# A change to a kernel

A Trainium2 kernel in raw Bass. Each change is traced through the code before it is run; then its result is given, and at the end why.

## The inputs

From the reference program:

~~~python
D_MODEL = 1024
BATCH = 1
SEQ = 2048
DEPTH = 1
DEC_BATCH = 1
DEC_SEQ = 32
PAST_LEN = 256
CHUNK = 64
N_META = 16
META_PAD = (-N_META) % CHUNK
HEAD_DIM = 64
A_HEADS = D_MODEL // 128
A_KV_HEADS = A_HEADS // 4
A_GROUP = A_HEADS // A_KV_HEADS
WINDOW = 128
WIN_CHUNKS = WINDOW // CHUNK
B_HEADS = D_MODEL // 256
SB_BLOCK = 128
C_HEADS = D_MODEL // 256
C_DK = HEAD_DIM
C_DV = HEAD_DIM
CONV_W = 4
GDN_CHUNK = 64
D_A = A_HEADS * HEAD_DIM
D_KV_A = A_KV_HEADS * HEAD_DIM
D_B = B_HEADS * HEAD_DIM
D_C = C_HEADS * C_DV
D_MIX = D_A + D_B + D_C
C_CONV = C_HEADS * (2 * C_DK + C_DV)
N_IN = D_A + 2 * D_KV_A + 3 * D_B + C_CONV + 2 * C_HEADS + D_MIX
RMS_EPS = 1e-6
NEG = -1e30
kernel_name = "hybrid_stream_swa_sb_gdn_step"
_drawn_inputs = setup_inputs
def setup_inputs(seed: int = 0) -> dict:
    key = jax.random.key(seed)
    ks = jax.random.split(key, 20)
    f32 = jnp.float32
    win_rows = min(WINDOW, PAST_LEN)
    nrm = lambda k, shape, scale: scale * jax.random.normal(k, shape, f32)
    dt = jnp.exp(jax.random.uniform(ks[15], (DEPTH, C_HEADS), f32, math.log(1e-3), math.log(1e-1)))
    return {
        'x_prompt': nrm(ks[0], (BATCH, SEQ, D_MODEL), 1.0),
        'x_sample': nrm(ks[1], (DEC_BATCH, DEC_SEQ, D_MODEL), 1.0),
        'cache_a_k': nrm(ks[2], (DEPTH, DEC_BATCH, win_rows, A_KV_HEADS, HEAD_DIM), 1.0),
        'cache_a_v': nrm(ks[3], (DEPTH, DEC_BATCH, win_rows, A_KV_HEADS, HEAD_DIM), 1.0),
        'cache_b_k': nrm(ks[4], (DEPTH, DEC_BATCH, PAST_LEN, B_HEADS, HEAD_DIM), 1.0),
        'cache_b_v': nrm(ks[5], (DEPTH, DEC_BATCH, PAST_LEN, B_HEADS, HEAD_DIM), 1.0),
        'state_c_conv': nrm(ks[6], (DEPTH, DEC_BATCH, CONV_W - 1, C_CONV), 1.0),
        'state_c_ssm': nrm(ks[7], (DEPTH, DEC_BATCH, C_HEADS, C_DK, C_DV), 0.1),
        'meta_tokens': nrm(ks[8], (N_META, D_MODEL), 1.0),
        'norm_pre': 1.0 + nrm(ks[9], (DEPTH, D_MODEL), 0.02),
        'norm_post': 1.0 + nrm(ks[10], (DEPTH, D_MODEL), 0.02),
        'w_in': nrm(ks[11], (DEPTH, D_MODEL, N_IN), D_MODEL ** -0.5),
        'w_out': nrm(ks[12], (DEPTH, D_MIX, D_MODEL), D_MIX ** -0.5),
        'sinks_a': nrm(ks[13], (DEPTH, A_HEADS), 0.5),
        'conv_c': nrm(ks[14], (DEPTH, CONV_W, C_CONV), CONV_W ** -0.5),
        'a_log_c': jnp.log(jax.random.uniform(ks[16], (DEPTH, C_HEADS), f32, 1.0, 16.0)),
        'dt_bias_c': dt + jnp.log(-jnp.expm1(-dt)),
        'onorm_c': 1.0 + nrm(ks[17], (DEPTH, C_DV), 0.02),
    }
def setup_inputs(seed=0):
    import zlib
    import numpy as np
    out = dict(_drawn_inputs(seed))
    spreads = {}
    factors = {}
    for name, (base, spread) in spreads.items():
        noise = np.random.default_rng([zlib.crc32(name.encode()), seed]).standard_normal(out[name].shape)
        drawn = base * np.exp(spread * noise) if base else spread * noise
        out[name] = __import__('jax').numpy.asarray(drawn.astype(out[name].dtype))
    for name, factor in factors.items():
        out[name] = (out[name] * factor).astype(out[name].dtype)
    return out
~~~

## The kernel

This version passes the check below. Parts that the changes do not touch are left out, as marked.

~~~python
from contextlib import ExitStack
import numpy as np
# ... lines 3 to 8 stand in the diff
AX = mybir.AxisListType
P = 128
D = 1024
KT = D // P
SEQ, NMETA, NSAMP, PAST, WIN = 2048, 16, 32, 256, 128
CH = 64
HD = 64
PAD = CH - NMETA
ROW0 = CH
SROW = ROW0 + SEQ
TILES = -(-(SROW + NSAMP) // P)
T = TILES * P
LAST = TILES - 1
SP0 = SROW - LAST * P
AH, AKV, BH, CHD = 8, 2, 4, 4
AG = AH // AKV
QA, KA, VA, QB, KB, VB, XC = 0, 512, 640, 768, 1024, 1280, 1536
AB, ZZ = 2304, 2312
NIN = 3336
VAW, VBW, ABW = 128, 256, 8
RV = VAW + VBW + ABW
SCALE = HD ** -0.5
NEG = -1e30
# ... lines 32 to 37 stand in the diff
C_ONE = C_EPS + 1
NCF = C_EPS + 2
M_ID, M_DT, M_A0, M_A1, M_A, M_B, M_PAD = 0, 128, 256, 384, 640, 896, 1024
NCB = M_PAD + 128
def shape_constants():
    r = np.arange(P)
    same = r[:, None] // CH == r[None, :] // CH
# ... lines 45 to 67 left out
def stream_layer(nc, io):
    top = ExitStack()
    with top:
        top.enter_context(nc.allow_non_contiguous_dma(reason="short vectors turned onto the partitions"))
# ... lines 72 to 75 left out
        def sb(name, shape, dt=F32, st=top):
            return st.enter_context(nc.sbuf_tensor(fresh(name), shape, dt))
        def pb(name, shape, st):
            return st.enter_context(nc.psum_tensor(fresh(name), shape, F32))
        def sem(name, st):
            return nc.alloc_semaphore(name=fresh(name))
# ... lines 82 to 90 stand in the diff
        eps = cf[:, C_EPS:C_EPS + 1]
        one = cf[:, C_ONE:C_ONE + 1]
        w_in = io["w_in"][0].rearrange("(k p) n -> p k n", p=P)
        def wide(ap, n, axis=1):
# ... lines 95 to 97 left out
            return a.to_broadcast(shape)
        def norm_and_transpose():
            with ExitStack() as st:
# ... lines 101 to 107 left out
                wv_in, row_ready, row_kept = (sem(n, st) for n in ("wv_in", "row_ready", "row_kept"))
                consts_in, zeroed, masks_cast = sem("consts_in", st), sem("zeroed", st), sem("masks_cast", st)
                x_in = [sem(f"x_in{i}", st) for i in range(3)]
                sq_done, ln_done, rstd_done = (sem(n, st) for n in ("sq_done", "ln_done", "rstd_done"))
                scaled, turned, kept = (sem(n, st) for n in ("scaled", "turned", "kept"))
                xp = io["x_prompt"][0]
                tile_of = lambda n: (0, LAST)[n] if n < 2 else n - 1
                with nc.Block() as block:
# ... lines 116 to 142 left out
                    def _(act):
                        def step(n, slot, col, landed):
                            act.wait_ge(x_in[slot], landed)
                            act.activation(junk[:, :], xin[:, slot, :], ACT.Square, accum_out=ssq[:, col]).then_inc(sq_done, 1)
                            act.wait_ge(sq_done, n + 1)
                            act.activation(lnv[:, col], ssq[:, col], ACT.Ln, bias=eps, scale=1.0 / D).then_inc(ln_done, 1)
                            act.wait_ge(ln_done, n + 1)
                            act.activation(rstd[:, col], lnv[:, col], ACT.Exp, scale=-0.5).then_inc(rstd_done, 1)
# ... lines 151 to 183 left out
                    def _(pe):
                        def turn(n):
# ... lines 186 to 190 left out
                            last.then_inc(turned, 1)
                        def row(n):
# ... lines 193 to 196 left out
                            for k in range(KT):
                                last = pe.matmul(acc[:, n % 2, 0:RV], hT[:, k, m * P:(m + 1) * P], wv[:, k, :],
                                                 start=(k == 0), stop=(k == KT - 1))
# ... lines 200 to 202 left out
                        for n in range(TILES):
                            if n + 1 < TILES:
                                turn(n + 1)
                            if n == 0:
# ... lines 207 to 214 stand in the diff
                self.acc = pb("side_acc", [P, 2, 512], st)
                self.w_in_slot = [sem(f"side_w_in{i}", st) for i in range(2)]
                self.acc_ready, self.sig_ready, self.staged = (sem(n, st) for n in ("side_acc_ready", "side_sig_ready", "side_staged"))
                self.stored = [sem(f"side_stored{i}", st) for i in range(2)]
            def products(self, pe, first, count):
                for p in range(first, min(first + count, self.pieces)):
                    n, k = divmod(p, KT)
                    t, b = divmod(n, NBLK)
                    c0, width = BLOCKS[b]
# ... lines 224 to 230 left out
                    if k == KT - 1:
                        last.then_inc(self.acc_ready, 1)
            def keep(self, act, n):
                width = BLOCKS[n % NBLK][1]
                act.wait_ge(self.acc_ready, n + 1)
                if n >= 2:
                    act.wait_ge(self.stored[n % 2], 16 * (n // 2))
                if self.kind == "copy":
                    act.activation(self.stage[:, n % 2, 0:width], self.acc[:, n % 2, 0:width], ACT.Copy).then_inc(self.staged, 1)
                else:
                    act.activation(self.stage[:, n % 2, 0:width], self.acc[:, n % 2, 0:width], ACT.Sigmoid).then_inc(self.sig_ready, 1)
            def gate(self, dve, n):
                width = BLOCKS[n % NBLK][1]
                dve.wait_ge(self.sig_ready, n + 1)
                dve.tensor_tensor(self.stage[:, n % 2, 0:width], self.acc[:, n % 2, 0:width], self.stage[:, n % 2, 0:width],
# ... lines 246 to 252 stand in the diff
                        sp.dma_start(wslot[:, t % 2, :, at:at + width], w_in[:, :, c0:c0 + width]).then_inc(self.w_in_slot[t % 2], 32 // len(segs))
                        at += width
                load(0)
                load(1)
                for n in range(self.units):
# ... lines 258 to 264 stand in the diff
                    sp.wait_ge(self.stored[i], 16 * ((self.units + 1 - i) // 2))
        def conv_and_gates(cx):
            NC = 6
            with ExitStack() as st:
                y = sb("y", [P, 2, T], st=st)
                sq = sb("sq", [P, NBLK, 512], st=st)
                rn = sb("rn", [P, NBLK, 512], st=st)
# ... lines 272 to 287 left out
                with nc.Block() as block:
                    @block.sync
                    def _(sp):
                        def load(c):
                            if c >= 2:
                                sp.wait_ge(acc_ready, NBLK * (c - 1))
                            sp.dma_start(wslot[:, c % 2], w_in[:, :, XC + c * P:XC + (c + 1) * P]).then_inc(w_in_slot[c % 2], 16)
# ... lines 295 to 307 left out
                        rows = lambda name: io[name][0, 0].rearrange("t h d -> t (h d)")
# ... lines 309 to 411 left out
                    def _(dve):
# ... lines 413 to 457 left out
                        def norm(c):
                            for b, (c0, w) in enumerate(BLOCKS):
                                n = NBLK * c + b
                                dve.wait_ge(rn_done, n + 1)
                                r = reg[:, c, c0:c0 + w]
                                dve.scalar_tensor_tensor(out=r, in0=r, scalar=SCALE if c < 2 else 1.0, in1=rn[:, b, 0:w],
                                                         op0=ALU.mult, op1=ALU.mult).then_inc(normed, 1)
# ... lines 465 to 468 left out
        def delta_net(cx, side_tiles):
            with ExitStack() as st:
                tg = sb("tg", [P, 4, P], st=st)
                dec = sb("dec", [P, 4, P], st=st)
                at = sb("at", [P, 4, P], st=st)
# ... lines 474 to 485 left out
                onorm = sb("onorm", [P, HD], st=st)
                b_dr = pb("b_dr", [P, 4, P], st)
                b_kq = pb("b_kq", [P, 2, 2, 2, P], st)
                b_lv = b_kq[:, 0].rearrange("p a q i -> p (a q) i")
                b_lt = b_kq[:, 1].rearrange("p a q i -> p (a q) i")
                b_s = pb("b_s", [P, 2, 512], st)
# ... lines 492 to 498 stand in the diff
                         "onorm_in out_done o_part").split()
                (tg_ready, dec_ready, dec_done, rows_ready, v_kept, rows_kept, kq_ready, at_ready, qk_ready, kd_ready, level,
                 xt0_ready, x_turned, x_kept, y_ready, y_kept, z_ready, x_new, ks_ready, r_ready, vn_ready, vn_kept,
                 ds_ready, state_ready, o_ready, o_sum, o_squared, o_rss, o_ln, o_rstd, o_scaled, o_normed, ot_ready, ot_kept,
                 onorm_in, out_done, o_part) = (sem(n, st) for n in names)
                lvl = lambda l: cf[:, C_LVL + l * P:C_LVL + (l + 1) * P]
# ... lines 505 to 511 stand in the diff
                    return S[:, 1] if c == 2 * TILES - 1 else S[:, 0]
                with nc.Block() as block:
                    @block.sync
                    def _(sp):
                        side.transfers(sp)
                    @block.gpsimd
                    def _(pool):
                        def triangle_gates(m):
                            if m:
                                pool.wait_ge(dec_ready, m)
                            pool.tensor_tensor(tg[:, :, :], wide(cf[:, C_TRI:C_TRI + P], 4),
                                               cx["g"][:, m, :].unsqueeze(2).to_broadcast([P, 4, P]), ALU.mult).then_inc(tg_ready, 1)
                        pool.dma_start(onorm[:, :], io["onorm_c"].to_broadcast([P, HD])).then_inc(onorm_in, 16)
# ... lines 525 to 553 left out
                    def _(pe):
# ... lines 555 to 560 left out
                        def rows(m):
                            pe.wait_ge(dec_done, 4 * m + 4)
                            for a in range(4):
                                last = pe.transpose(b_dr[:, a, :], reg[:, 2 + a, cols(m)], ident)
                            last.then_inc(rows_ready, 1)
# ... lines 566 to 811 left out
        def key_rows(dve_src, n_tiles, first_tile, outs):
            with ExitStack() as st:
                kr = sb("kr", [P, 4, len(dve_src) * P], st=st)
                bank = pb("bank", [P, 4, 512], st)
                turned, kept = sem("turned", st), sem("kept", st)
                stored = [sem(f"stored{i}", st) for i in range(4)]
# ... lines 818 to 864 left out
        def window_attention():
            with ExitStack() as st:
# ... lines 867 to 881 left out
                spilled = [sem(f"spilled{b}", st) for b in range(NBLK)]
                qk_in = [sem(f"qk_in{b}", st) for b in range(NBLK)]
                vA = vrow
                units = [(m, j) for m in range(TILES + 1) for j in range(AKV)]
                N = len(units)
# ... lines 887 to 898 left out
                with nc.Block() as block:
# ... lines 900 to 911 left out
                    def _(pe):
# ... lines 913 to 915 left out
                        def scores(n):
# ... lines 917 to 924 left out
                            for a in range(0, AG, 2):
                                if m < TILES:
                                    at = M_A0 if m == 0 else (M_A1 if m == 1 else M_A)
# ... lines 928 to 996 left out
                    def _(dve):
# ... lines 998 to 1015 left out
                        def norm(n):
                            m, j = units[n]
                            R, K = rows_of(m), keys(m)
                            dve.wait_ge(sink_exp, n + 1)
                            dve.wait_ge(exp_done, AG * (n + 1))
                            dve.tensor_tensor(den[0:R, n % 2, :], den[0:R, n % 2, :], se[0:R, n % 2, :], ALU.add).then_inc(den_ready, 1)
                            dve.wait_ge(den_ready, n + 1)
                            dve.reciprocal(rd[0:R, n % 2, :], den[0:R, n % 2, :]).then_inc(recip_ready, 1)
                            dve.wait_ge(recip_ready, n + 1)
                            for g in range(AG):
                                x = pr[0:R, n % 2, g, 0:K]
                                dve.tensor_scalar(x, x, rd[0:R, n % 2, g:g + 1], None, ALU.mult).then_inc(normed, 1)
                        def keep(n):
# ... lines 1029 to 1033 left out
                            part = key_tiles(m, j)[-1][1]
                            if m == 0:
                                dve.memset(pt[:, n % 2, 1, :, :], 0.0).then_inc(pt_kept_dve, 1)
                            else:
                                dve.tensor_copy(pt[part, n % 2, 1, :, 0:R], b_pt[0:part.stop - part.start, 1, :, 0:R]).then_inc(pt_kept_dve, 1)
                        def keep_out(m):
                            dve.wait_ge(o_ready, 2 * m + 2)
                            q0, cnt = (SROW, NSAMP) if m == TILES else (m * P, SP0 if m == LAST else P)
                            dve.tensor_copy(reg[:, 0:AG, q0:q0 + cnt], b_o[:, m % 2, :, 0:cnt]).then_inc(o_kept, 1)
                        for n in range(N + 3):
                            if n < N:
                                bias(n)
                            if n < N:
                                norm(n)
                            if 1 <= n <= N:
                                keep(n - 1)
                            if n >= 3 and (n - 3) % 2:
# ... lines 1051 to 1056 stand in the diff
                vc = sb("vc", [P, 2, VBW], st=st)
                kcT = sb("kcT", [P, 2, PAST], st=st)
                keepb = sb("keepb", [P, 3, KC], st=st)
                beta = sb("beta", [P, 4, KC], st=st)
                prod = sb("prod", [P, 2, T + 1], st=st)
                wt = sb("wt", [P, 2, 4, P], st=st)
# ... lines 1063 to 1077 stand in the diff
                for m in range(TILES + 1):
                    for h in range(BH):
                        if m == TILES:
                            steps.append((m, h, 0, PAST + NSAMP, True, True))
# ... lines 1082 to 1085 left out
                N = len(steps)
# ... lines 1087 to 1101 left out
                def keep_weights(eng, s, copy):
# ... lines 1103 to 1110 left out
                    if len(full) == len(tiles_):
                        copy(wt[:, s % 2, 0:len(full), 0:R], b_w[:, s % 2, 0:len(full), 0:R]).then_inc(wt_kept, 1)
                    else:
                        copy(wt[:, s % 2, 0:len(full), 0:R], b_w[:, s % 2, 0:len(full), 0:R]).then_inc(part_kept, 1)
                        eng.wait_ge(part_kept, steps[s][1] + 1)
                        copy(wt[new, s % 2, len(full), 0:R], b_w[0:NSAMP, s % 2, len(full), 0:R]).then_inc(wt_kept, 1)
                with nc.Block() as block:
                    @block.sync
                    def _(sp):
                        for name, dst in (("cache_b_k", kc), ("cache_b_v", vc)):
                            sp.dma_start(dst[:, :, :], io[name][0, 0].rearrange("(t p) h d -> p t (h d)", p=P)).then_inc(cache_in, 16)
                        for b, (c0, w) in enumerate(BLOCKS):
                            sp.dma_start(mix[0:4, :, c0:c0 + w].rearrange("k p t -> p k t"), reg[:, 0:4, c0:c0 + w]).then_inc(spilled[b], 16)
                            sp.dma_start(reg[:, KS:KS + 2, c0:c0 + w], uT[7:9, :, c0:c0 + w].rearrange("k p t -> p k t")).then_inc(qk_in[b], 16)
# ... lines 1125 to 1130 stand in the diff
                        for a in range(2):
                            for t in range(2):
                                last = pe.transpose(b_w[:, 0, 2 * a + t, :], kc[:, t, a * P:(a + 1) * P], ident)
                        last.then_inc(turned, 1)
                        pe.wait_ge(kct_kept, 1)
                        def scores(s):
                            m, h, k0, nk, first, last_ = steps[s]
# ... lines 1138 to 1141 left out
                            if s >= 2:
                                pe.wait_ge(keep_ready, s - 1)
                                pe.wait_ge(beta_ready, s - 1)
# ... lines 1145 to 1170 left out
                        def values(s):
                            m, h, k0, nk, first, last_ = steps[s]
# ... lines 1173 to 1175 left out
                            pair = row // 2
# ... lines 1177 to 1192 left out
                    def _(act):
                        def sigmoids(s):
                            m, h, k0, nk, first, last_ = steps[s]
                            R = rows_of(m)
                            act.wait_ge(z_ready, s + 1)
                            if s >= 3:
                                act.wait_ge(prod_ready, s - 2)
                            act.activation(keepb[0:R, s % 3, 0:nk], b_z[0:R, s % 2, 0:nk], ACT.Sigmoid, scale=-SCALE).then_inc(keep_ready, 1)
                            if s >= 4:
                                act.wait_ge(wt_ready, s - 3)
                            act.activation(beta[0:R, s % 4, 0:nk], b_z[0:R, s % 2, 0:nk], ACT.Sigmoid, scale=SCALE).then_inc(beta_ready, 1)
                        def keep(s):
                            keep_weights(act, s, lambda o, i: act.activation(o, i, ACT.Copy))
                        for s in range(N + 4):
                            if s >= 4 and s % 2:
                                keep(s - 4)
                            if s < N:
                                sigmoids(s)
                                for n in side_units(s):
# ... lines 1212 to 1223 stand in the diff
                        dve.tensor_copy(kcT[:, :, :], b_w[:, 0, :, :].rearrange("p (a t) k -> p a (t k)", a=2)).then_inc(kct_kept, 1)
                        def scan(s):
                            m, h, k0, nk, first, last_ = steps[s]
                            R, row = rows_of(m), rowno[s]
                            if first:
                                if row >= 2:
                                    dve.wait_ge(w_ready, row_end[row - 2])
                                dve.memset(prod[0:R, row % 2, k0 + nk:k0 + nk + 1], 1.0).then_inc(one_ready, 1)
                                dve.wait_ge(one_ready, row + 1)
                            else:
                                dve.wait_ge(prod_ready, s)
                            dve.wait_ge(keep_ready, s + 1)
                            kv = keepb[0:R, s % 3, 0:nk][:, ::-1]
                            dve.tensor_tensor_scan(prod[0:R, row % 2, k0:k0 + nk][:, ::-1], kv, kv, prod[0:R, row % 2, k0 + nk:k0 + nk + 1],
                                                   ALU.mult, ALU.bypass).then_inc(prod_ready, 1)
                        def keep_out(pair):
                            m, a = pair // 2, pair % 2
                            q0, cnt = (SROW, NSAMP) if m == TILES else (m * P, SP0 if m == LAST else P)
                            dve.tensor_copy(reg[:, QS + a, q0:q0 + cnt], b_o[:, pair % 2, 0:cnt]).then_inc(o_kept, 1)
                        for s in range(N + 5):
                            if s >= 4 and s - 4 < N and s % 2 == 0:
                                keep_weights(dve, s - 4, lambda o, i: dve.tensor_copy(o, i))
                            if s < N:
                                scan(s)
                                for n in side_units(s):
                                    side.gate(dve, n)
                            if s >= 5:
                                e = s - 5
                                if steps[e][5] and steps[e][1] % 2:
# ... lines 1253 to 1398 stand in the diff
            with nc.cleanup_on_exit():
                work(*args, **kwargs)
        stage(norm_and_transpose)
        with ExitStack() as st:
            cx = {n: sb("cx_" + n, [P, TILES, 4], st=st) for n in ("g", "ngc", "beta", "eg", "neg_eg", "ekd")}
            cx["gl"] = sb("cx_gl", [P, TILES, 2, 2], st=st)
            cx["S"] = sb("cx_S", [P, 2, 2, HD], st=st)
# ... lines 1406 to 1416 stand in the diff
_OUTS = [("y_prompt", (1, SEQ, D)), ("y_sample", (1, NSAMP, D)),
         ("p_a_k", (1, 1, WIN, AKV, HD)), ("p_a_v", (1, 1, WIN, AKV, HD)),
         ("p_b_k", (1, 1, NMETA + SEQ, BH, HD)), ("p_b_v", (1, 1, NMETA + SEQ, BH, HD)),
         ("p_c_conv", (1, 1, 3, 768)), ("p_c_ssm", (1, 1, CHD, HD, HD)),
         ("s_a_k", (1, 1, WIN, AKV, HD)), ("s_a_v", (1, 1, WIN, AKV, HD)),
         ("s_b_k", (1, 1, NSAMP, BH, HD)), ("s_b_v", (1, 1, NSAMP, BH, HD)),
         ("s_c_conv", (1, 1, 3, 768)), ("s_c_ssm", (1, 1, CHD, HD, HD))]
def build(nc, arrays):
    io = {}
    for name, a in arrays.items():
        io[name] = nc.dram_tensor("in_" + name, a.shape, mybir.dt.from_np(a.dtype), kind="ExternalInput").ap()
    for name, shape in _OUTS:
        io[name] = nc.dram_tensor("out_" + name, shape, F32, kind="ExternalOutput").ap()
    for name, tiles in (("mix", KT), ("uT", 9), ("sz", KT)):
        io[name] = nc.dram_tensor(name + "_scratch", (tiles, P, T), F32, kind="Internal").ap()
# ... lines 1432 to 1441 left out
~~~

## The check

Each version is built for the chip and then run in the instruction-level simulator with its race detector on. The run must end, and the outputs must be finite and agree with the reference within bounds. A version can fail by a data race, a semaphore race, a deadlock, NaN or inf, wrong values, a read of memory that it has not written, or a refusal by the build. The simulator fills memory that was never written with NaN and refuses most reads of bytes that still belong to an earlier tile. The race detector takes semaphore waits and drains, with what follows from them, as order. Queue order serves between TensorE's matmuls and transposes, except in the row-tile case below; on another engine it does not order a compute instruction's write after an earlier compute instruction's read, whatever the distance. It also counts as data races, when nothing orders them, two engines on one PSUM bank and 32-partition quadrant, reads included; two matmuls from different row tiles of one tiling mode into one bank and quadrant; and two Pool instructions in which different Q7 cores both read or both write the same 16 partitions, the cores being counted from each operand's start partition. A wait on an engine's compute instruction covers its earlier compute instructions. Most reads of SBUF or PSUM bytes last written under another tensor's name are refused, padding included.

## Change 1, to the kernel above

~~~diff
--- before.py
+++ after.py
@@ -3,6 +3,7 @@
 import concourse.bass as bass
 from concourse import mybir
 F32 = mybir.dt.float32
+F32R = mybir.dt.float32r
 BF16 = mybir.dt.bfloat16
 ALU = mybir.AluOpType
 ACT = mybir.ActivationFunctionType
@@ -32,6 +33,7 @@
 LN_EXP = "natural_log_exp_and_others"
 BLOCKS = [(512 * b, min(512, T - 512 * b)) for b in range(-(-T // 512))]
 NBLK = len(BLOCKS)
+RAWZ = 3
 LEVELS = 6
 C_ID, C_TRI, C_BLK, C_LO, C_HI, C_LVL = 0, 128, 256, 384, 512, 640
 C_EPS = C_LVL + LEVELS * P
@@ -82,9 +84,10 @@
         cf = sb("cf", [P, NCF])
         cb = sb("cb", [P, NCB], BF16)
         hT = sb("hT", [P, KT, T])
-        reg = sb("reg", [P, 6, T])
-        vrow = sb("vrow", [P, TILES, RV])
-        wslot = sb("wslot", [P, 2, KT, P])
+        mixers = top.enter_context(ExitStack())
+        reg = sb("reg", [P, 6, T], st=mixers)
+        vrow = sb("vrow", [P, TILES, RV], st=mixers)
+        wslot = sb("wslot", [P, 2, KT, P], st=mixers)
         mix, uT, sz = io["mix"], io["uT"], io["sz"]
         ident = cf[:, C_ID:C_ID + P]
         identb = cb[:, M_ID:M_ID + P]
@@ -207,8 +210,8 @@
                                 pe.wait_ge(wv_in, 48)
                             row(n)
         class SideProjection:
-            def __init__(self, st, kind, tiles, scratch):
-                self.kind, self.tiles, self.scratch = kind, tiles, scratch
+            def __init__(self, st, kind, tiles):
+                self.kind, self.tiles = kind, tiles
                 self.units = NBLK * len(tiles)
                 self.pieces = KT * self.units
                 self.stage = sb("side_stage", [P, 2, 512], st=st)
@@ -246,7 +249,7 @@
                                   ALU.mult).then_inc(self.staged, 1)
             def transfers(self, sp):
                 def load(t):
-                    at, segs = 0, self.tiles[t]
+                    at, segs = 0, self.tiles[t][0]
                     if t >= 2:
                         sp.wait_ge(self.acc_ready, NBLK * (t - 1))
                     for c0, width in segs:
@@ -258,7 +261,7 @@
                     t, b = divmod(n, NBLK)
                     c0, width = BLOCKS[b]
                     sp.wait_ge(self.staged, n + 1)
-                    sp.dma_start(self.scratch[t][:, c0:c0 + width], self.stage[:, n % 2, 0:width]).then_inc(self.stored[n % 2], 16)
+                    sp.dma_start(self.tiles[t][1][:, c0:c0 + width], self.stage[:, n % 2, 0:width]).then_inc(self.stored[n % 2], 16)
                     if b == NBLK - 1 and t + 2 < len(self.tiles):
                         load(t + 2)
                 for i in range(2):
@@ -492,7 +495,7 @@
                 b_ds = b_s[:, 0, 4 * HD:6 * HD]
                 b_ot = b_s[:, 1, 4 * HD:8 * HD]
                 b_vn = pb("b_vn", [P, 2, 4, HD], st)
-                side = SideProjection(st, "copy", side_tiles, uT)
+                side = SideProjection(st, "copy", side_tiles)
                 names = ("tg_ready dec_ready dec_done rows_ready v_kept rows_kept kq_ready at_ready qk_ready kd_ready level "
                          "xt0_ready x_turned x_kept y_ready y_kept z_ready x_new ks_ready r_ready vn_ready vn_kept "
                          "ds_ready state_ready o_ready o_sum o_squared o_rss o_ln o_rstd o_scaled o_normed ot_ready ot_kept "
@@ -505,7 +508,7 @@
                 cols = lambda m: slice(m * P, (m + 1) * P)
                 NL = LEVELS - 1
                 S = cx["S"]
-                POINTS = [3, 1, 1, 1] + [2, 1, 1] * 4 + [1]
+                POINTS = [4, 2, 1, 1] + [2, 2, 1] * 4 + [1]
                 FIRST = [[m * sum(POINTS) + sum(POINTS[:p]) for p in range(len(POINTS))] for m in range(TILES)]
                 assert TILES * sum(POINTS) >= side.pieces
                 def state(c):
@@ -1051,6 +1054,7 @@
                                 keep_out((n - 3) // 2)
         def stick_breaking(side_tiles):
             KC = 512
+            TAIL = 16
             QS, KS = 0, 4
             with ExitStack() as st:
                 kc = sb("kc", [P, 2, VBW], st=st)
@@ -1063,15 +1067,15 @@
                 b_z = pb("b_z", [P, 2, KC], st)
                 b_w = pb("b_w", [P, 2, 4, P], st)
                 b_o = pb("b_o", [P, 2, 512], st)
-                side = SideProjection(st, "silu", side_tiles, sz)
+                side = SideProjection(st, "silu", side_tiles)
                 spilled = [sem(f"spilled{b}", st) for b in range(NBLK)]
                 qk_in = [sem(f"qk_in{b}", st) for b in range(NBLK)]
-                names = ("cache_in turned kct_kept z_ready keep_ready beta_ready one_ready prod_ready w_ready wt_ready wt_kept o_ready o_kept part_kept").split()
+                names = ("cache_in turned kct_kept z_ready keep_ready beta_ready one_ready prod_ready w_ready wt_ready wt_kept o_ready o_kept part_kept wo_in o_stored").split()
                 (cache_in, turned, kct_kept, z_ready, keep_ready, beta_ready, one_ready, prod_ready, w_ready, wt_ready, wt_kept, o_ready,
-                 o_kept, part_kept) = (sem(n, st) for n in names)
+                 o_kept, part_kept, wo_in, o_stored) = (sem(n, st) for n in names)
                 new = slice(SP0, SP0 + NSAMP)
                 def side_piece(s):
-                    return side.pieces * s // (N - 1)
+                    return side.pieces * min(s, N - TAIL) // (N - TAIL)
                 def side_units(s):
                     return range(side_piece(s) // KT, min(side_piece(s + 1) // KT, side.units))
                 steps = []
@@ -1125,6 +1129,13 @@
                             sp.wait_ge(spilled[b], 16)
                             sp.dma_start(reg[:, QS:QS + 2, c0:c0 + w], uT[5:7, :, c0:c0 + w].rearrange("k p t -> p k t")).then_inc(qk_in[b], 16)
                         side.transfers(sp)
+                        sp.wait_ge(side.acc_ready, side.units)
+                        wo = io["w_out"][0]
+                        for g in range(AG):
+                            for j in range(AKV):
+                                sp.dma_start(hT[j * CH:(j + 1) * CH, g, 0:D], wo[(j * AG + g) * HD:(j * AG + g + 1) * HD, :]).then_inc(wo_in, 16)
+                        sp.dma_start(hT[:, AG:KT, 0:D], wo[AH * HD:D, :].rearrange("(k p) n -> p k n", p=P)).then_inc(wo_in, 16)
+                        sp.wait_ge(wo_in, 16 * (AH + 1))
                     @block.tensor
                     def _(pe):
                         pe.wait_ge(cache_in, 32)
@@ -1212,12 +1223,20 @@
                                     side.keep(act, n)
                     @block.gpsimd
                     def _(pool):
+                        def store_outputs(b, tiles_done):
+                            c0, w = BLOCKS[b]
+                            pool.wait_ge(o_kept, 2 * tiles_done)
+                            pool.dma_start(mix[4:6, :, c0:c0 + w].rearrange("k p t -> p k t"), reg[:, QS:QS + 2, c0:c0 + w]).then_inc(o_stored, 16)
                         for s, (m, h, k0, nk, first, last_) in enumerate(steps):
+                            if first and h == 0 and m > 1 and m % 4 == 1:
+                                store_outputs(m // 4 - 1, m - 1)
                             R = rows_of(m)
                             pool.wait_ge(prod_ready, s + 1)
                             pool.wait_ge(beta_ready, s + 1)
                             w = beta[0:R, s % 4, 0:nk]
                             pool.tensor_tensor(w, w, prod[0:R, rowno[s] % 2, k0 + 1:k0 + nk + 1], ALU.mult).then_inc(w_ready, 1)
+                        store_outputs(NBLK - 1, TILES + 1)
+                        pool.wait_ge(o_stored, 16 * NBLK)
                     @block.vector
                     def _(dve):
                         dve.wait_ge(turned, 1)
@@ -1253,146 +1272,159 @@
                                     dve.wait_ge(o_ready, e + 1)
                                     keep_out(rowno[e] // 2)
         def output():
+            MIX0, Z0 = D, D + 3 * P
             with ExitStack() as st:
-                MIX0 = D
+                whi, wlo = (sb(n, [P, KT, D], F32R, st=st) for n in ("whi", "wlo"))
+                mhi, mlo = (sb(n, [P, 3, KT, P], F32R, st=st) for n in ("mhi", "mlo"))
+                zsig = sb("zsig", [P, 3, RAWZ, P], st=st)
                 gpost = sb("gpost", [P, D], st=st)
                 xres = sb("xres", [P, 3, D], st=st)
                 ssq, lnv, rstd = (sb(n, [P, 3], st=st) for n in ("ssq", "lnv", "rstd"))
                 yy = sb("yy", [P, 3, D], st=st)
                 b_y = pb("b_y", [P, 3, D], st)
-                wo_in = sem("wo_in", st)
-                mix_in = [sem(f"mix_in{i}", st) for i in range(3)]
-                spilled, gated = sem("spilled", st), sem("gated", st)
-                zin = sb("zin", [P, 3, KT, P], st=st)
-                x_in = [sem(f"x_in{i}", st) for i in range(3)]
-                y_out = [sem(f"y_out{i}", st) for i in range(3)]
-                y_ready, sq_done, ln_done, rstd_done, normed, summed = (sem(n, st) for n in
-                                                                      ("y_ready", "sq_done", "ln_done", "rstd_done", "normed", "summed"))
-                xp, wo = io["x_prompt"][0], io["w_out"][0]
-                yp = io["y_prompt"][0]
+                mix_in, x_in, y_out = ([sem(f"{n}{i}", st) for i in range(3)] for n in ("mix_in", "x_in", "y_out"))
+                names = "gpost_in w_hi w_lo z_sig z_gated gated m_hi m_lo y_ready sq_done ln_done rstd_done normed summed".split()
+                (gpost_in, w_hi, w_lo, z_sig, z_gated, gated, m_hi, m_lo, y_ready, sq_done, ln_done, rstd_done, normed,
+                 summed) = (sem(n, st) for n in names)
+                xp, yp = io["x_prompt"][0], io["y_prompt"][0]
+                LOOPS = (TILES - 8) // 3
+                mtile = lambda s: hT[:, :, MIX0 + s * P:MIX0 + (s + 1) * P]
+                ztile = lambda s, k: hT[:, 0:k, Z0 + s * P:Z0 + (s + 1) * P]
+                exact = lambda n: isinstance(n, int)
+                def rows(ap, n, base):
+                    return ap[bass.ds(n * P + base, P), :]
+                def steps(eng, step):
+                    def written_out(n):
+                        step(lambda d: (n + d, (n + d) % 3, (n + d) // 3), lambda d: n + d < TILES)
+                    for n in range(3):
+                        written_out(n)
+                    with eng.Fori(0, LOOPS) as i:
+                        for u in range(3):
+                            step(lambda d: (3 * i + (u + 3 + d), (u + d) % 3, i + (1 + (u + d) // 3)), lambda d: True)
+                    for n in range(3 * LOOPS + 3, TILES):
+                        written_out(n)
+                def reuse(eng, semaphore, n):
+                    if not exact(n) or n >= 3:
+                        eng.wait_ge(semaphore, n - 2)
                 with nc.Block() as block:
-                    def rows(ap, n, base):
-                        return ap[bass.ds(n * P + base, P), :]
                     @block.sync
                     def _(sp):
-                        for b, (c0, w) in enumerate(BLOCKS):
-                            sp.dma_start(mix[4:6, :, c0:c0 + w].rearrange("k p t -> p k t"), reg[:, 0:2, c0:c0 + w]).then_inc(spilled, 16)
-                        for g in range(AG):
-                            for j in range(AKV):
-                                sp.dma_start(hT[j * CH:(j + 1) * CH, g, 0:D], wo[(j * AG + g) * HD:(j * AG + g + 1) * HD, :]).then_inc(wo_in, 16)
-                        sp.dma_start(hT[:, AG:KT, 0:D], wo[AH * HD:D, :].rearrange("(k p) n -> p k n", p=P)).then_inc(wo_in, 16)
-                        sp.dma_start(gpost[:, :], io["norm_post"].to_broadcast([P, D])).then_inc(wo_in, 16)
-                        def load(n, s):
-                            if not isinstance(n, int) or n >= 3:
-                                sp.wait_ge(y_ready, n - 2)
-                            c = slice(n * P, (n + 1) * P) if isinstance(n, int) else bass.ds(n * P, P)
-                            sp.dma_start(hT[:, :, MIX0 + s * P:MIX0 + (s + 1) * P], mix[:, :, c].rearrange("k p t -> p k t")).then_inc(mix_in[s], 16)
-                            sp.dma_start(zin[:, s], sz[:, :, c].rearrange("k p t -> p k t")).then_inc(mix_in[s], 16)
-                            if not isinstance(n, int) or n >= 3:
-                                sp.wait_ge(summed, n - 2)
-                            if isinstance(n, int) and n == 0:
+                        def load(n, s, q):
+                            c = slice(n * P, (n + 1) * P) if exact(n) else bass.ds(n * P, P)
+                            reuse(sp, m_lo, n)
+                            sp.dma_start(mtile(s), mix[:, :, c].rearrange("k p t -> p k t")).then_inc(mix_in[s], 16)
+                            sp.dma_start(ztile(s, KT), sz[:, :, c].rearrange("k p t -> p k t")).then_inc(mix_in[s], 16)
+                            reuse(sp, summed, n)
+                            if exact(n) and n == 0:
                                 sp.dma_start(xres[CH:P, s, :], xp[0:CH, :]).then_inc(x_in[s], 32)
-                            elif isinstance(n, int) and n == LAST:
+                            elif exact(n) and n == LAST:
                                 sp.dma_start(xres[0:SP0, s, :], xp[SEQ - SP0:SEQ, :]).then_inc(x_in[s], 16)
                                 sp.dma_start(xres[SP0:SP0 + NSAMP, s, :], io["x_sample"][0]).then_inc(x_in[s], 16)
                             else:
                                 sp.dma_start(xres[:, s, :], rows(xp, n, -CH)).then_inc(x_in[s], 32)
-                        sp.wait_ge(spilled, 16 * NBLK)
-                        load(0, 0)
-                        load(1, 1)
-                        load(2, 2)
-                        with sp.Fori(0, (TILES - 5) // 3) as i:
-                            for u in range(3):
-                                load(3 * i + (u + 3), u)
-                        for n in range(LAST - 1, TILES):
-                            load(n, n % 3)
+                        def step(ahead, has):
+                            n, s, q = ahead(0)
+                            if exact(n) and n == 1:
+                                sp.dma_start(gpost[:, :], io["norm_post"].to_broadcast([P, D])).then_inc(gpost_in, 16)
+                            load(n, s, q)
+                        steps(sp, step)
                     @block.tensor
                     def _(pe):
-                        pe.wait_ge(wo_in, 160)
-                        def step(n, s):
-                            pe.wait_ge(gated, n + 1)
-                            if not isinstance(n, int) or n >= 3:
-                                pe.wait_ge(normed, n - 2)
+                        def step(ahead, has):
+                            n, s, q = ahead(0)
+                            pe.wait_ge(m_lo, n + 1)
+                            reuse(pe, normed, n)
                             for c in range(2):
+                                cols = slice(c * 512, (c + 1) * 512)
                                 for k in range(KT):
-                                    last = pe.matmul(b_y[:, s, c * 512:(c + 1) * 512], hT[:, k, MIX0 + s * P:MIX0 + (s + 1) * P],
-                                                     hT[:, k, c * 512:(c + 1) * 512], start=(k == 0), stop=(k == KT - 1))
+                                    if exact(n) and n == 0 and c == 0:
+                                        pe.wait_ge(w_lo, k + 1)
+                                    for p, (m_, w_) in enumerate(((mhi, whi), (mhi, wlo), (mlo, whi))):
+                                        last = pe.matmul(b_y[:, s, cols], m_[:, s, k, :], w_[:, k, cols],
+                                                         start=(k == 0 and p == 0), stop=(k == KT - 1 and p == 2))
                             last.then_inc(y_ready, 1)
-                        for n in range(3):
-                            step(n, n)
-                        with pe.Fori(0, (TILES - 5) // 3) as i:
-                            for u in range(3):
-                                step(3 * i + (u + 3), u)
-                        for n in range(LAST - 1, TILES):
-                            step(n, n % 3)
+                        steps(pe, step)
                     @block.scalar
                     def _(act):
-                        def step(n, s):
+                        def z_sigmoid(n, s, q):
+                            act.wait_ge(mix_in[s], 32 * q + 32)
+                            reuse(act, z_gated, n)
+                            act.activation(zsig[:, s], ztile(s, RAWZ), ACT.Sigmoid).then_inc(z_sig, 1)
+                        def high(n, s, q):
+                            act.wait_ge(gated, n + 1)
+                            reuse(act, y_ready, n)
+                            act.activation(mhi[:, s], mtile(s), ACT.Copy).then_inc(m_hi, 1)
+                        def inverse_rms(n, s, q):
                             act.wait_ge(y_ready, n + 1)
-                            if not isinstance(n, int) or n >= 3:
-                                act.wait_ge(y_out[s], y_stored(n, s))
+                            if not exact(n) or n >= 3:
+                                act.wait_ge(y_out[s], 32 * q)
                             act.activation(yy[:, s], b_y[:, s, :], ACT.Square, accum_out=ssq[:, s:s + 1]).then_inc(sq_done, 1)
                             act.wait_ge(sq_done, n + 1)
                             act.activation(lnv[:, s:s + 1], ssq[:, s:s + 1], ACT.Ln, bias=eps, scale=1.0 / D).then_inc(ln_done, 1)
                             act.wait_ge(ln_done, n + 1)
                             act.activation(rstd[:, s:s + 1], lnv[:, s:s + 1], ACT.Exp, scale=-0.5).then_inc(rstd_done, 1)
-                        it = {}
-                        def y_stored(n, s):
-                            return 32 * (n // 3) if isinstance(n, int) else it["i"] * 32 + 32
-                        for n in range(3):
-                            step(n, n)
-                        with act.Fori(0, (TILES - 5) // 3) as i:
-                            it["i"] = i
-                            for u in range(3):
-                                step(3 * i + (u + 3), u)
-                        for n in range(LAST - 1, TILES):
-                            step(n, n % 3)
+                        def step(ahead, has):
+                            if has(2):
+                                z_sigmoid(*ahead(2))
+                            if has(1):
+                                high(*ahead(1))
+                            inverse_rms(*ahead(0))
+                        z_sigmoid(0, 0, 0)
+                        z_sigmoid(1, 1, 0)
+                        for k in range(KT):
+                            act.activation(whi[:, k, :], hT[:, k, 0:D], ACT.Copy).then_inc(w_hi, 1)
+                        high(0, 0, 0)
+                        steps(act, step)
                     @block.vector
                     def _(dve):
-                        dve.wait_ge(wo_in, 160)
-                        def gate(n, s, landed):
-                            m_ = hT[:, :, MIX0 + s * P:MIX0 + (s + 1) * P]
-                            dve.wait_ge(mix_in[s], landed)
-                            dve.tensor_tensor(m_, m_, zin[:, s], ALU.mult).then_inc(gated, 1)
-                        def norm(n, s):
+                        def gate(n, s, q):
+                            dve.wait_ge(mix_in[s], 32 * q + 32)
+                            dve.wait_ge(z_gated, n + 1)
+                            dve.tensor_tensor(mtile(s), mtile(s), ztile(s, KT), ALU.mult).then_inc(gated, 1)
+                        def low(n, s, q):
+                            dve.wait_ge(m_hi, n + 1)
+                            dve.tensor_tensor(mlo[:, s], mtile(s), mhi[:, s].bitcast(F32), ALU.subtract).then_inc(m_lo, 1)
+                        def norm(n, s, q):
                             dve.wait_ge(rstd_done, n + 1)
                             dve.scalar_tensor_tensor(out=yy[:, s], in0=b_y[:, s, :], scalar=rstd[:, s:s + 1], in1=gpost[:, :],
                                                      op0=ALU.mult, op1=ALU.mult).then_inc(normed, 1)
-                        for n in range(3):
-                            gate(n, n, 32)
-                        norm(0, 0)
-                        with dve.Fori(0, (TILES - 5) // 3) as i:
-                            for u in range(3):
-                                gate(3 * i + (u + 3), u, 32 * i + 64)
-                                norm(3 * i + (u + 1), (u + 1) % 3)
-                        for n in range(LAST - 1, TILES):
-                            gate(n, n % 3, 32 * (n // 3 + 1))
-                            norm(n - 2, (n - 2) % 3)
-                        norm(LAST - 1, (LAST - 1) % 3)
-                        norm(LAST, LAST % 3)
+                        def step(ahead, has):
+                            if has(1):
+                                gate(*ahead(1))
+                                low(*ahead(1))
+                            norm(*ahead(0))
+                        gate(0, 0, 0)
+                        for k in range(KT):
+                            dve.wait_ge(w_hi, k + 1)
+                            dve.tensor_tensor(wlo[:, k, :], hT[:, k, 0:D], whi[:, k, :].bitcast(F32), ALU.subtract).then_inc(w_lo, 1)
+                        low(0, 0, 0)
+                        dve.wait_ge(gpost_in, 16)
+                        steps(dve, step)
                     @block.gpsimd
                     def _(pool):
-                        def step(n, s, landed, part):
+                        def z_gate(n, s, q):
+                            pool.wait_ge(z_sig, n + 1)
+                            pool.tensor_tensor(ztile(s, RAWZ), ztile(s, RAWZ), zsig[:, s], ALU.mult).then_inc(z_gated, 1)
+                        def result(n, s, q):
+                            part = slice(CH, P) if exact(n) and n == 0 else slice(0, SP0 + NSAMP if exact(n) and n == LAST else P)
                             pool.wait_ge(normed, n + 1)
-                            pool.wait_ge(x_in[s], landed)
+                            pool.wait_ge(x_in[s], 32 * q + 32)
                             pool.tensor_tensor(yy[part, s], yy[part, s], xres[part, s, :], ALU.add).then_inc(summed, 1)
                             pool.wait_ge(summed, n + 1)
-                        step(0, 0, 32, slice(CH, P))
-                        pool.dma_start(yp[0:CH, :], yy[CH:P, 0]).then_inc(y_out[0], 32)
-                        for n in (1, 2):
-                            step(n, n, 32, slice(0, P))
-                            pool.dma_start(yp[n * P - CH:(n + 1) * P - CH, :], yy[:, n]).then_inc(y_out[n], 32)
-                        with pool.Fori(0, (TILES - 5) // 3) as i:
-                            for u in range(3):
-                                step(3 * i + (u + 3), u, 32 * i + 64, slice(0, P))
-                                pool.dma_start(rows(yp, 3 * i + (u + 3), -CH), yy[:, u]).then_inc(y_out[u], 32)
-                        n = LAST - 1
-                        step(n, n % 3, 32 * (n // 3 + 1), slice(0, P))
-                        pool.dma_start(yp[n * P - CH:(n + 1) * P - CH, :], yy[:, n % 3]).then_inc(y_out[n % 3], 32)
-                        n = LAST
-                        step(n, n % 3, 32 * (n // 3 + 1), slice(0, SP0 + NSAMP))
-                        pool.dma_start(yp[SEQ - SP0:SEQ, :], yy[0:SP0, n % 3]).then_inc(y_out[n % 3], 16)
-                        pool.dma_start(io["y_sample"][0], yy[SP0:SP0 + NSAMP, n % 3]).then_inc(y_out[n % 3], 16)
+                            if exact(n) and n == 0:
+                                pool.dma_start(yp[0:CH, :], yy[CH:P, 0]).then_inc(y_out[s], 32)
+                            elif exact(n) and n == LAST:
+                                pool.dma_start(yp[SEQ - SP0:SEQ, :], yy[0:SP0, s]).then_inc(y_out[s], 16)
+                                pool.dma_start(io["y_sample"][0], yy[SP0:SP0 + NSAMP, s]).then_inc(y_out[s], 16)
+                            else:
+                                pool.dma_start(rows(yp, n, -CH), yy[:, s]).then_inc(y_out[s], 32)
+                        def step(ahead, has):
+                            if has(2):
+                                z_gate(*ahead(2))
+                            result(*ahead(0))
+                        z_gate(0, 0, 0)
+                        z_gate(1, 1, 0)
+                        steps(pool, step)
                         for s in range(3):
                             pool.wait_ge(y_out[s], 32 * len([n for n in range(TILES) if n % 3 == s]))
         def stage(work, *args, **kwargs):
@@ -1406,11 +1438,14 @@
             stage(conv_and_gates, cx)
             pair = lambda c0, g: [(c0 + g * HD, HD), (c0 + (AG + g) * HD, HD)]
             tile = lambda c0: [(c0, P)]
-            stage(delta_net, cx, [pair(QA, g) for g in range(AG)] + [tile(c) for c in (KA, QB, QB + P, KB, KB + P)])
+            qk_tiles = [pair(QA, g) for g in range(AG)] + [tile(c) for c in (KA, QB, QB + P, KB, KB + P)]
+            z_tiles = [(segs, sz[n]) for n, segs in enumerate([pair(ZZ, g) for g in range(AG)] + [tile(ZZ + AH * HD + i * P) for i in range(4)])]
+            stage(delta_net, cx, [(segs, uT[n]) for n, segs in enumerate(qk_tiles)] + z_tiles[0:RAWZ])
         stage(window_attention)
         stage(key_rows, [4], 2, LAST - 1, a_key_stores)
-        stage(stick_breaking, [pair(ZZ, g) for g in range(AG)] + [tile(ZZ + AH * HD + i * P) for i in range(4)])
+        stage(stick_breaking, z_tiles[RAWZ:])
         stage(key_rows, [4, 5], TILES, 0, b_key_stores)
+        mixers.close()
         stage(output)
 _INS = ["x_prompt", "x_sample", "cache_a_k", "cache_a_v", "cache_b_k", "cache_b_v", "state_c_conv", "state_c_ssm", "meta_tokens",
         "norm_pre", "norm_post", "w_in", "w_out", "sinks_a", "conv_c", "a_log_c", "dt_bias_c", "onorm_c"]
~~~

### Trace

1. Hunks in order.
- `F32R`, `RAWZ = 3` added.
- `reg`, `vrow`, `wslot` move to the stack `mixers`, closed before `output`.
- `SideProjection`: each tile is (segments, DRAM destination).
- `delta_net`: `POINTS` grows; three z tiles join the "copy" projection into `sz[0:3]`.
- `stick_breaking`: `TAIL = 16`, semaphores `wo_in`, `o_stored`; `side_piece` ends early; SP loads `w_out` into `hT[:, :, 0:D]`; Pool stores `reg[:, 0:2]` to `mix[4:6]`.
- `output`: rewritten; `whi`, `wlo`, `mhi`, `mlo` (F32R), `zsig`; z lands in `hT` at `Z0`; three matmuls per k; new semaphores.
- Tile lists and `mixers.close()`.

2. Sizes. T = 2176, TILES = 17, LAST = 16, SP0 = 64, NBLK = 5 (last width 128). `delta_net` has 12 tiles: 60 units, 480 pieces. sum(POINTS) = 8 + 20 + 1 = 29, 17·29 = 493 ≥ 480, so the assert holds; the list still has 17 entries. `stick_breaking` has 5 tiles, 25 units, 200 pieces. `Z0` = 1408, and the last z slot ends at 1792 < 2176.

3. SBUF in `output`, bytes per partition: `hT` 69632, `cf` 1410·4 = 5640, `cb` 2304, `whi`+`wlo` 65536, `mhi`+`mlo` 24576, `zsig` 4608, `gpost` 4096, `xres` 12288, `yy` 12288, statistics 36. The total is about 201004, below about 208 KiB. This needs `mixers` (52224 + 26656 + 8192) freed, which `mixers.close()` does after the last `key_rows`. Each new tile is written under its own name before it is read. PSUM `b_y` is 6 banks as before.

4. Does the `w_out` load overwrite `hT` while PE still reads it? `sp.wait_ge(side.acc_ready, side.units)` waits for 25, the last side matmul. `side_piece(N - TAIL)` = 200, so all 25 units are issued by step N−16. The nine DMAs give 144 = 16·(AH+1). Other readers of `hT` in this stage would lie in left-out lines; the printed ones have none.

5. `store_outputs`. `keep_out(pair)` increments `o_kept` once per pair, two per tile. At m = 5, 9, 13 and 17 blocks 0 to 3 are stored after `o_kept` ≥ 8, 16, 24, 32. Block 0 is columns 0 to 511, tiles 0 to 3, pairs 0 to 7: covered. Block 4 waits for 36, all pairs including the sample; `o_stored` totals 80.
Can the wait block? At the first step s0 of m = 5, pair 7 ended at e ≤ s0−5, since tile 4 has at least four steps. DVE runs `keep_out` in trip e+5 ≤ s0, after that trip's `scan`; it needs `w_ready` of earlier steps only, which Pool has given. For m = 17 the same count holds. No cycle shows.
Tile 3 columns are no longer written after `keep_out`; the incoming `qk_in` DMA precedes PE's reads and so `o_kept`.

6. Loop shape. LOOPS = 3. Written out: 0 to 2 and 12 to 16; the loop covers 3 to 11. For i = 0, u = 0, d = 2: n = 5, slot 2, q = 1, which is 5//3. For i = 2, u = 2, d = 2: n = 13, slot 1, q = 2+1+1 = 4 = 13//3. `has(2)` at n = 15 is false. Every counter reaches 17 in order.

7. Slot loads. `reuse(sp, m_lo, n)` waits for `low(n−3)`. That follows `m_hi`, `gated`, `z_gated` and `z_sig` of tile n−3, so every reader and writer of `mtile(s)` and `ztile(s)` is finished. `mix_in[s]` gets two DMAs of 16 per tile and all waits are at 32q+32; the next pair is issued only after `m_lo`. `x_in` follows `summed` n−2 the same way. `z_gate` writes `ztile` after `z_sig`, which follows `mix_in`; `zsig` reuse waits on `z_gated` n−2.

8. Deadlock in the pipeline? ACT step n starts with `z_sigmoid(n+2)`, needing load n+2, needing `m_lo` ≥ n, that is `low(n−1)`, done in DVE step n−2 after `high(n−1)` from ACT step n−2. SP also waits for `summed` n from load n+2 before load n+3: `result(n−1)` in Pool step n−1, after `z_gate(n+1)`. Pool step n waits on `z_sig` n+3 from ACT step n, which comes first there. DVE step n needs `z_gated` n+2 (Pool step n−1) and `m_hi` n+2 (ACT step n). At the start: ACT sigmoids 0 and 1, Pool gates both, DVE `gate(0)`, ACT `high(0)`, `low(0)`; `gpost` is issued before load 1. The chain moves forward.

9. `mhi`, `mlo` reuse. `high(n)` waits for `y_ready` n−2, so PE has finished tile n−3, which followed `low(n−3)`'s read of `mhi`. `low(n)` writes `mlo[s]` after `m_hi` n+1, and inherits that. `low(n)` reads `mtile` written by `gate(n)` on the same engine, ordered through `gated` → `high` → `m_hi`. Closed by those waits.

10. `whi`, `wlo`. `w_hi` k+1 orders `wlo`; PE waits on `w_lo` k+1 in tile 0, c = 0, although `m_lo` ≥ 1 already covers it since `low(0)` follows on DVE. The weights in `hT[:, k, 0:D]` come from the earlier stage, ended by the `wo_in` wait.

11. `yy`, `ssq`, `rstd`, `b_y`. ACT's Square writes `yy[s]` after `y_out[s]` ≥ 32q, which follows `norm(n−3)` and its read of `rstd`. `norm` reads `b_y` after `rstd_done`, so ACT and DVE do not meet in a bank; PE rewrites after `normed` n−2. Tile 0 stores with 32 and LAST with 16+16. Semaphore waits at 32q are whole values, and the next store on that slot follows the wait.

12. Values. `sz[0:3]` hold raw z, and sigmoid times z is applied in `output`; tiles 3 to 7 arrive as silu from `stick_breaking`, with destinations `sz[n]` kept by the enumeration. The product hi·hi + hi·lo + lo·hi drops only lo·lo. One `start` per bank group, 24 matmuls. Pad columns: `mix[4:6]` columns 2144 to 2175 come from `reg` as before and fall on rows that are not stored.

13. Legality. F32R tiles are written by ACT Copy and DVE subtract and read by PE as F32R, and by DVE through `bitcast(F32)`. The Trainium skill mentions float32r matmuls and a DMA cast rule only; no DMA writes these tiles. Whether the builder accepts an F32R output of ACT or DVE, the Trainium skill does not say. Pool touches SBUF only, both operands starting at equal partitions. The two prologue `z_gate` calls use the same cores on the same partitions; `result` with `part` 64:128 is followed by a wait on `summed`, but it directly follows `z_gate(2)`, which starts at partition 0.

14. That pair at n = 0. Pool issues `z_gate(2)` over partitions 0 to 127, then `result(0)` on 64 to 127. Counted from the start partition, partitions 64 to 79 are core 4 in the first and core 0 in the second: different cores on the same 16 partitions. Is there order? `result(0)` waits for `normed` ≥ 1. `norm(0)` follows `gate(1)`, which waited for `z_gated` ≥ 2 only; `low(1)` waited for `high(1)`, after `z_sigmoid(2)`, not `z_gate(2)`. `x_in[0]` follows nothing of Pool. No wait reaches `z_gated` 3. The check counts both-read or both-write by different cores on the same 16 partitions as a race.

15. Weighing. Counts, space and values close. Step 14 finds an unordered Pool pair of the listed kind on every schedule; the doubt is whether the rule also demands the same bytes, as the tensors differ. The F32R build question is unsupported by a printed rule. The forecast is a data race at `z_gate(2)` against `result(0)`.

Verdict before the run: it fails with a data race (chance of passing: 42 in 100).

### Result

The version failed with a data race.

~~~text
RaceCondition: Serialization hazard (Pool instruction with Q7 core 4 reading SBUF partitions 64-79 then Pool instruction with Q7 core 0 reading SBUF partitions 64-79): the earlier instruction is Pool instruction #383 and engine Pool is only synchronized with Pool instructions through #382 when the current instruction issues; two Q7 cores both reading, or both writing, the same 16 SBUF partitions at the same time can corrupt data and hang the Pool engine (seen on trn2 hardware). Make the Pool engine wait for the earlier instruction's completion before it issues the current one.
Earlier instruction:
I-16150 :  PL TensorTensor wait:S[z_sig_271]>=3 out=[dt.float32@hT_3_set+1664:[[17408, 128], [2176, 3], [1, 128]]] in=[dt.float32@hT_3_set+1664:[[17408, 128], [2176, 3], [1, 128]], dt.float32@zsig_251_set+768:[[1152, 128], [1, 384]]] op=AluOpType.mult  update:S[z_gated_272]++1
Current instruction:
I-16153 :  PL TensorTensor wait:S[x_in0_262]>=32 out=[dt.float32@yy_257_set+196608:[[3072, 64], [1, 1024]]] in=[dt.float32@yy_257_set+196608:[[3072, 64], [1, 1024]], dt.float32@xres_253_set+196608:[[3072, 64], [1, 1024]]] op=AluOpType.add  update:S[summed_281]++1
~~~

## Trying a fix

Step 14 found this pair: #383 is `z_gate(2)`, core 4 on partitions 64-79; the current instruction is `result(0)`, core 0 there. A repair needs `z_gated` at 3 before `result(0)`. Full-height results and LAST's slice start at partition 0, so no other printed pair in `output` shifts cores.

~~~diff
--- before.py
+++ after.py
@@ -1408,4 +1408,6 @@
                         def result(n, s, q):
                             part = slice(CH, P) if exact(n) and n == 0 else slice(0, SP0 + NSAMP if exact(n) and n == LAST else P)
+                            if exact(n) and n == 0:
+                                pool.wait_ge(z_gated, 3)
                             pool.wait_ge(normed, n + 1)
                             pool.wait_ge(x_in[s], 32 * q + 32)
~~~

Three `z_gate` calls precede `result(0)`, so the wait for 3 covers #383 and the compute instructions Pool issued before it. It cannot block: `z_sigmoid(2)` needs only load 2. The following `z_gate(3)` comes after the existing wait on `summed`. Later increments of `z_gated` follow the new wait on Pool. What remains is a second fault hidden behind the race, such as wrong values from the F32R products; the counts and slot reuses show none. Chance of passing: 85 in 100.

The patched version passed the check.

The run confirms that the added wait on `z_gated` orders the pair; the patched version was not run on a chip. The patch cures the fault, with the change kept; it gives up only the overlap of `z_gate(2)` with `result(0)`. "no other printed pair in `output` shifts cores" is false: `result(0)` then `z_gate(3)` does too, ordered by `summed`. "needs only load 2" omits `high(0)`, which ACT runs first and which waits for `gated`.

## Why change 1 failed

The rule comes from the check: Q7 cores are counted from each operand's start partition, and two that both read or both write the same 16 partitions need an order between them, even in different tensors. Before the change, the add on partitions 64 to 127 was the first Pool instruction of `output`.

The message says such overlap can corrupt data and hang Pool on trn2. The Trainium skill, "GPSIMD Engine Reference", agrees that consecutive Pool instructions are no barrier between cores.

The trace in hindsight. Step 14 decided it, and its deciding claims hold. The result settles step 15's doubt: the rule does not demand the same bytes, as the operands lie in different tensors. It also settles step 13's question: the build accepted the F32R outputs, and the patched version's values agree with the reference. Step 4 rested on left-out readers of `hT`, and step 5's step counts on left-out lines that fill `steps`; the patched version keeps both places as the change wrote them, and it passed.

To carry over. When a change adds a Pool compute instruction, look for others whose operands start at another partition (such as a slice from 64). Where different cores then both read or both write the same 16 partitions, check that semaphore waits or an explicit drain order the two, directly or through other engines, even if the tensors differ and other Pool instructions lie between.
